# A change to a kernel

A Trainium2 kernel in Tile. Each change is traced through the code before it is run; then its result is given, and at the end why.

## The inputs

From the reference program:

~~~python
D_MODEL = 1024
BATCH = 1
SEQ = 1024
DEPTH = 2
N_META = 16
SB_HEAD_DIM = 64
SB_WIDTH = D_MODEL // 2
SB_HEADS = SB_WIDTH // SB_HEAD_DIM
SB_BLOCK = 128
S5_WIDTH = D_MODEL - SB_WIDTH
S5_GROUP = 16
S5_GROUPS = S5_WIDTH // S5_GROUP
S5_STATE = 64
DN_HEAD_DIM = 128
DN_WIDTH = D_MODEL
DN_HEADS = DN_WIDTH // DN_HEAD_DIM
DN_CONV = 4
DN_CHUNK = 64
D_FF = 4 * D_MODEL
N_EVEN = (DEPTH + 1) // 2
N_ODD = DEPTH // 2
EPS = 1e-6
kernel_name = 'hybrid_stickbreak_s5_gated_deltanet'
_first_inputs = setup_inputs
_narrow_inputs = setup_inputs
~~~

The reference program's inputs, by name, type and shape:

~~~text
x: float32 [1, 1024, 1024]
meta_tokens: float32 [16, 1024]
pre_mix_norm: float32 [2, 1024]
post_mix_norm: float32 [2, 1024]
pre_mlp_norm: float32 [2, 1024]
post_mlp_norm: float32 [2, 1024]
mlp_w1: float32 [2, 1024, 4096]
mlp_w2: float32 [2, 4096, 1024]
w_in_even: float32 [1, 1024, 2048]
w_out_even: float32 [1, 1024, 1024]
sb_out_norm: float32 [1, 512]
s5_lambda_re: float32 [1, 32, 64]
s5_lambda_im: float32 [1, 32, 64]
s5_log_dt: float32 [1, 32]
s5_b_re: float32 [1, 32, 64, 16]
s5_b_im: float32 [1, 32, 64, 16]
s5_c_re: float32 [1, 32, 16, 64]
s5_c_im: float32 [1, 32, 16, 64]
s5_d: float32 [1, 512]
s5_w_glu: float32 [1, 512, 512]
s5_b_glu: float32 [1, 512]
s5_out_norm: float32 [1, 512]
w_in_odd: float32 [1, 1024, 4112]
dn_conv_w: float32 [1, 4, 3072]
dn_a_log: float32 [1, 8]
dn_dt_bias: float32 [1, 8]
dn_out_norm: float32 [1, 128]
w_out_odd: float32 [1, 1024, 1024]
~~~

## The kernel

This version passes the check below. Parts that the changes do not touch are left out, as marked.

~~~python
import math
import numpy as np
import concourse.bacc as _bacc
import concourse.bass as bass
import concourse.tile as _tile
from concourse import mybir
from concourse.bass_utils import run_bass_kernel_spmd
F32 = mybir.dt.float32
F32R = mybir.dt.float32r
BF16 = mybir.dt.bfloat16
I32 = mybir.dt.int32
AF = mybir.ActivationFunctionType
ALU = mybir.AluOpType
AX = mybir.AxisListType
NT = 1040
D = 1024
SLOT = 1048
EPS = 1e-6
CH = ((0, 352), (352, 344), (696, 344))
CH2 = ((16, 344), (360, 344), (704, 336))
TT = ((0, 16),) + tuple((16 + 128 * i, 128) for i in range(8))
NC8 = NT // 8
CH3 = ((16, 384), (400, 384), (784, 256))
G_PREMIX, G_POSTMIX, G_PREMLP, G_POSTMLP = 0, 16, 32, 48
G_SB, G_S5, G_D, G_BGLU, G_DN, G_CONV = 64, 68, 72, 76, 80, 81
G_N = G_CONV + 96
C_ID, C_ONE, C_TRI, C_MSK, C_MT = 0, 128, 256, 384, 512
C_N = 640
TWO_PI = 2 * math.pi
CW1 = 6.28125
CW2 = 2029.0 / 2 ** 20
CW3 = TWO_PI - CW1 - CW2
L2H = 0.693359375
L2L = math.log(2.0) - L2H
MAGIC = 12582912.0
WAIT = "wait"
def f(ap):
    return ap.bitcast(F32)
class Net:
    def __init__(self, nc, tc, io, dbg, sb, ps, dr):
        self.nc, self.tc, self.io, self.dbg = nc, tc, io, dbg
        self.sb, self.ps, self.dr = sb, ps, dr
        self.bg, self.busy, self.count, self.period = [], False, 0, 1
        self.done, self.wide, self.clock = set(), False, 0.0
    def step(self, strand):
        self.busy, was = True, self.busy
        going = False
        while strand:
            try:
                going = next(strand[0]) is not WAIT
                break
            except StopIteration:
                strand.pop(0)
        self.busy = was
        return going
    def tick(self, n=1):
        if self.busy:
            return
        if self.wide:
            for _ in range(n):
                for s in list(self.bg):
                    self.step(s)
            return
        idle = 0
        while n > 0 and idle < len(self.bg):
            s = self.bg.pop(0)
            self.bg.append(s)
            idle += 1
            if self.step(s):
                n -= 1
                idle = 0
    def wait_for(self, *names):
        while not self.done.issuperset(names):
            yield WAIT
    def task(self, gen, name):
        yield from gen
        self.done.add(name)
    def until(self, name, strand=None):
        while name not in self.done:
            if strand is None or not self.step(strand):
                self.clock += 0.5
                self.tick()
    def beat(self):
        self.count += 1
        if self.count >= self.period and not self.busy:
            self.count = 0
            self.tick()
    @staticmethod
    def rest(n):
        for _ in range(n):
            yield
    def pause(self, us):
        t = self.clock + us
        while self.clock < t:
            yield WAIT
    def finish(self):
        while any(self.bg):
            self.clock += 1.0
            self.tick()
    def tap(self, name, ap):
        if self.dbg is not None and name in self.dbg:
            o = self.nc.dram_tensor("dbg_" + name, tuple(ap.shape), F32, kind="ExternalOutput").ap()
            self.nc.gpsimd.dma_start(o, ap)
    def slot(self, name, dt=F32):
        return self.sb.tile([128, SLOT], dt, tag="r4", name=name, bufs=NSLOT)
    def tmp(self, name, dt=F32):
        return self.sb.tile([128, 512], dt, tag="tmp", name=name, bufs=NTMP)
    def small(self, shape, name, dt=F32, bufs=2):
        return self.sp.tile(list(shape), dt, tag=name, name=name, bufs=bufs)
    def mm(self):
        return self.ps.tile([128, 512], F32, tag="mm", name="mm", bufs=3)
    def tr(self):
        return self.ps.tile([128, 512], F32, tag="tr", name="tr", bufs=3)
    def ax(self):
        return self.ps.tile([128, 512], F32, tag="ax", name="ax", bufs=2)
    def raw(self):
        return self.sb.tile([128, NT], F32, tag="wraw", name="wraw", bufs=2)
    def weight(self, src, n=1024, spare=False, fast=False):
        nc = self.nc
        raw = self.raw()
        nc.sync.dma_start(raw[:, :n], src)
        if spare:
            hi, lo = self.slot("whi", F32R), self.slot("wlo", F32R)
        else:
            hi = self.sb.tile([128, 1024], F32R, tag="whi", name="whi", bufs=4)
            lo = self.sb.tile([128, 1024], F32R, tag="wlo", name="wlo", bufs=4)
        if fast and HA:
            nc.scalar.copy(hi[:, :n], raw[:, :n])
        else:
            nc.vector.tensor_copy(hi[:, :n], raw[:, :n])
        (nc.vector if fast else nc.gpsimd).tensor_sub(lo[:, :n], raw[:, :n], f(hi[:, :n]))
        return hi, lo
    def unit(self, pt, kts, wap, rhs, o, n):
        nc = self.nc
        kts = list(kts)
        for i, k in enumerate(kts):
            wh, wl = wap(k)
            h, l = rhs(k)
            nc.tensor.matmul(pt, wh, h[:, o:o + n], start=i == 0, stop=False)
            nc.tensor.matmul(pt, wh, l[:, o:o + n], start=False, stop=False)
            nc.tensor.matmul(pt, wl, h[:, o:o + n], start=False, stop=i == len(kts) - 1)
            self.clock += n / 800
            self.beat()
    def gemm(self, mts, kts, wap, rhs, chunks, order, evac, hook=None):
        mts = list(mts)
        cs = range(len(chunks))
        todo = [(m, c) for m in mts for c in cs] if order == "m" else [(m, c) for c in cs for m in mts]
        for i, (m, c) in enumerate(todo):
            if order == "c" and i == len(mts) * (len(chunks) - 1) and hook is None:
                self.finish()
            o, n = chunks[c]
            pt = self.mm()
            self.unit(pt[:, :n], kts, lambda k: wap(m, k), rhs, o, n)
            evac(m, c, pt[:, :n])
            if hook is not None:
                hook(m, c)
    def rowscale(self, cols, n, nsub, invd):
        nc = self.nc
        sub = n // nsub
        pt = self.ax()
        for j in range(nsub):
            nc.tensor.matmul(pt[:sub, j:j + 1], cols(j, sub), self.ones[:, :1], start=True, stop=True)
        r = self.sb.tile([128, 4], F32, tag="rs_r", name="rs_r", bufs=2)
        nc.scalar.activation(r[:sub, :nsub], pt[:sub, :nsub], AF.Sqrt, bias=self.eps[:sub], scale=invd)
        nc.vector.reciprocal(r[:sub, :nsub], r[:sub, :nsub])
        return self.spread(r, sub, nsub)
    def spread(self, r, sub, nsub):
        nc = self.nc
        dg = self.tmp("diag")
        n = nsub * sub
        nc.vector.tensor_tensor(
            dg[:sub, :n].rearrange("p (j t) -> p j t", j=nsub),
            self.ident[:sub, :sub].unsqueeze(1).to_broadcast([sub, nsub, sub]),
            r[:sub, :nsub].unsqueeze(2).to_broadcast([sub, nsub, sub]),
            op=ALU.mult,
        )
        pb = self.ax()
        nc.tensor.matmul(pb[:, :n], self.ones[:sub, :], dg[:sub, :n], start=True, stop=True)
        return pb
    def split(self, hi, lo, src, gain=None, lo_eng=None):
        nc = self.nc
        if gain is None:
            nc.scalar.copy(hi, src)
            (lo_eng or nc.vector).tensor_sub(lo, src, f(hi))
        else:
            nc.scalar.activation(hi, src, AF.Copy, scale=gain)
            nc.vector.scalar_tensor_tensor(lo, src, gain, f(hi), op0=ALU.mult, op1=ALU.subtract)
    def norm_in(self, st, m, c, chunks, hsn, gcol):
        nc = self.nc
        o, n = chunks[c]
        if m == 0:
            nc.scalar.activation(st["ssq"][:, o:o + n], hsn, AF.Square)
        else:
            sq = self.tmp("sq")
            nc.scalar.activation(sq[:, :n], hsn, AF.Square)
            nc.gpsimd.tensor_add(st["ssq"][:, o:o + n], st["ssq"][:, o:o + n], sq[:, :n])
        self.split(st["hi"][m][:, o:o + n], st["lo"][m][:, o:o + n], hsn, gain=self.gains[:, gcol + m:gcol + m + 1])
    def norm_row(self, st, c, chunks):
        o, n = chunks[c]
        pb = self.rowscale(lambda j, sub: st["ssq"][:, o + j * sub:o + (j + 1) * sub], n, 4, 1.0 / D)
        self.nc.scalar.copy(st["rb"][:, o:o + n], pb[:, :n])
    def new_state(self):
        return {
            "hi": [self.slot("ahi", F32R) for _ in range(8)], "lo": [self.slot("alo", F32R) for _ in range(8)],
            "ssq": self.slot("ssq"), "rb": self.slot("rb"),
        }
    def pieces(self, src, c, chunks, eng, mid=None):
        o, n = chunks[c]
        per = SLOT // n
        out = []
        for j in range(0, 8, per):
            if mid is not None and j == 4:
                mid()
            x, w = self.slot("hs"), min(per, 8 - j)
            eng.dma_start(x[:, :w * n].rearrange("p (j t) -> p j t", j=w), src[:, j:j + w, o:o + n])
            out += [x[:, i * n:i * n + n] for i in range(w)]
        return out
    def first_norm(self):
        st = self.new_state()
        xs, self.w_u = [], {}
        def load(m):
            self.w_u[m] = self.weight(self.io["wine"][12 + m], fast=m < FU)
        fetch = lambda c, mid=None: xs.append(self.pieces(self.io["x0"], c, CH, self.nc.sync, mid))
        fetch(0, lambda: load(0))
        load(1)
        for m, x in enumerate(xs[0]):
            self.norm_in(st, m, 0, CH, x, G_PREMIX)
            if m == 6:
                fetch(1)
        self.norm_row(st, 0, CH)
        load(2)
        fetch(2)
        load(3)
        def rows():
            for c in (1, 2):
                for m, x in enumerate(xs[c]):
                    self.norm_in(st, m, c, CH, x, G_PREMIX)
                    yield
                self.norm_row(st, c, CH)
                self.done.add(("row", c))
                yield
        return st, rows()
    def residual(self, acc, ssq, reuse, gpost, hs_old, gpre, chunks):
        nc = self.nc
        last = len(chunks) - 1
        st = new = None
        if gpre is not None:
            st = {"hi": [self.slot("ahi", F32R) for _ in range(8)], "lo": reuse, "ssq": self.slot("ssq"), "rb": self.slot("rb")}
            new = self.dr.tile([128, 8, NT], F32, tag=f"hsd{self.uid()}", name="hsd", bufs=1)
        hs, pb = {}, {}
        def piece(c, m):
            o, n = chunks[c]
            if m == 0:
                pb[c] = self.rowscale(lambda j, sub: ssq[:, o + j * sub:o + (j + 1) * sub], n, 4, 1.0 / D)
            t, x = acc[m][:, o:o + n], hs[c][m]
            nc.vector.scalar_tensor_tensor(t, t, self.gains[:, gpost + m:gpost + m + 1], pb[c][:, :n], op0=ALU.mult, op1=ALU.mult)
            (nc.gpsimd if st is None and c == last and m % 3 == 1 else nc.vector).tensor_add(x, t, x)
            if st is None:
                nc.sync.dma_start(self.io["out"][m, :, o - 16:o - 16 + n], x)
            else:
                nc.sync.dma_start(new[:, m, o:o + n], x)
                self.norm_in(st, m, c, chunks, x, gpre)
                if m == 7 and c == last:
                    self.norm_row(st, c, chunks)
        def rest():
            yield from self.rest(R0)
            for m in range(8):
                if m == ROW:
                    self.norm_row(st, 1, chunks)
                piece(last, m)
                yield
        def hook(m, c):
            if m == 0:
                hs[c] = self.pieces(hs_old, c, chunks, nc.sync)
            if c > 0:
                piece(c - 1, m)
            if c == last and m == RM and st is not None:
                self.norm_row(st, 0, chunks)
            if c == last and m == 7:
                if st is None:
                    for m in range(8):
                        piece(c, m)
                else:
                    self.bg, self.period = [[rest()]], RP
        return st, new, hook
    _uid = 0
    def uid(self):
        Net._uid += 1
        return Net._uid
    def sq_acc(self, ssq, m, first, src, o, n):
        nc = self.nc
        if first:
            nc.scalar.activation(ssq[:, o:o + n], src, AF.Square)
        else:
            sq = self.tmp("sq")
            nc.scalar.activation(sq[:, :n], src, AF.Square)
            nc.gpsimd.tensor_add(ssq[:, o:o + n], ssq[:, o:o + n], sq[:, :n])
    def mlp_ahead(self, layer):
        self.w_up = {m: self.weight(self.io["w1"][layer, m], fast=FA >> m & 1) for m in range(4)}
    def mlp(self, layer, st, hs_d, chunks, gpre, ahead=None):
        nc = self.nc
        w1, w2 = self.io["w1"], self.io["w2"]
        hid = {}
        acc = None
        def up(ms, order):
            W = self.w_up if ms[0] == 0 else {m: self.weight(w1[layer, m]) for m in ms}
            def ev(m, c, pt):
                if m not in hid:
                    hid[m] = (self.slot("hh", F32R), self.slot("hl", F32R))
                o, n = chunks[c]
                t1, t2 = self.tmp("t1"), self.tmp("t2")
                nc.vector.scalar_tensor_tensor(t1[:, :n], pt, 0.0, st["rb"][:, o:o + n], op0=ALU.max, op1=ALU.mult)
                nc.scalar.activation(t2[:, :n], t1[:, :n], AF.Square)
                self.split(hid[m][0][:, o:o + n], hid[m][1][:, o:o + n], t2[:, :n])
            self.gemm(ms, range(8), lambda m, k: tuple(w[:, k * 128:(k + 1) * 128] for w in W[m]), lambda k: (st["hi"][k], st["lo"][k]), chunks, order, ev)
        def down(ks, last=False):
            first = ks[0] == 0
            W = {k: self.weight(w2[layer, k]) for k in ks}
            out, hook, ch = None, None, chunks
            if last:
                if ahead is None:
                    ch = CH3
                if ahead is not None:
                    ahead()
                ssq = self.slot("ssq_o")
                reuse = [t for k in ks for t in hid[k]]
                *out, hook = self.residual(acc, ssq, reuse, G_POSTMLP + 8 * layer, hs_d, gpre, ch)
            def ev(m, c, pt):
                o, n = ch[c]
                if first:
                    nc.scalar.copy(acc[m][:, o:o + n], pt)
                else:
                    nc.vector.tensor_add(acc[m][:, o:o + n], pt, acc[m][:, o:o + n])
                if last:
                    self.sq_acc(ssq, m, m == 0, acc[m][:, o:o + n], o, n)
            self.gemm(range(8), ks, lambda m, k: tuple(w[:, m * 128:(m + 1) * 128] for w in W[k]), lambda k: hid[k], ch, "c" if last else "m", ev, hook)
            for k in ks:
                del hid[k]
            return out
        up([0, 1, 2, 3], "c")
        acc = [self.slot("acc") for _ in range(8)]
        down([0, 1])
        up([4], "m")
        for g in range(1, 14):
            if g > 1:
                up([2 * g + 2], "m")
            down([2 * g, 2 * g + 1])
            up([2 * g + 3], "m")
        up([30], "m")
        up([31], "m")
        return down([28, 29, 30, 31], True)
    def exp_exact(self, out, x):
        nc = self.nc
        t = [self.small([128, 16], f"ee{i}", bufs=2) for i in range(4)]
        xc, k, r, p = t
        ki = self.small([128, 16], "eei", I32, bufs=2)
        v = nc.vector
        v.tensor_scalar(xc, x, -88.0, 88.0, op0=ALU.max, op1=ALU.min)
        v.tensor_scalar(k, xc, 1.0 / math.log(2.0), MAGIC, op0=ALU.mult, op1=ALU.add)
        v.tensor_scalar_add(k, k, -MAGIC)
        v.scalar_tensor_tensor(r, k, -L2H, xc, op0=ALU.mult, op1=ALU.add)
        v.scalar_tensor_tensor(r, k, -L2L, r, op0=ALU.mult, op1=ALU.add)
        v.tensor_scalar_mul(p, r, 1.0 / 5040)
        for c in (1.0 / 720, 1.0 / 120, 1.0 / 24, 1.0 / 6, 0.5, 1.0):
            v.scalar_tensor_tensor(p, p, c, r, op0=ALU.add, op1=ALU.mult)
        v.tensor_scalar_add(k, k, 127.0)
        v.tensor_copy(ki, k)
        v.tensor_scalar(ki, ki, 23, None, op0=ALU.logical_shift_left)
        v.scalar_tensor_tensor(out, p, 1.0, ki.bitcast(F32), op0=ALU.add, op1=ALU.mult)
    def s5_params(self):
        nc, v = self.nc, self.nc.vector
        sm = lambda n: self.small([128, 16], "s5" + n, bufs=1)
        lam = self.small([128, 48], "s5lam", bufs=1)
        nc.sync.dma_start(lam, self.io["s5lam"])
        bc = self.slot("s5bc")
        nc.sync.dma_start(bc[:, :1024], self.io["s5bc"])
        b_re, b_im, c_re, c_im = (bc[:, 256 * i:256 * i + 256].rearrange("p (j q) -> p j q", j=16) for i in range(4))
        li = lam[:, 16:32]
        lr, dt, mag, ang, t, k, cs, sn = (sm(n) for n in ("lr", "dt", "mag", "ang", "t", "k", "cs", "sn"))
        v.tensor_scalar_min(lr, lam[:, 0:16], -1e-4)
        self.exp_exact(dt, lam[:, 32:48])
        v.tensor_mul(t, lr, dt)
        self.exp_exact(mag, t)
        v.tensor_mul(ang, li, dt)
        v.tensor_scalar(k, ang, 1.0 / TWO_PI, MAGIC, op0=ALU.mult, op1=ALU.add)
        v.tensor_scalar_add(k, k, -MAGIC)
        for c in (CW1, CW2, CW3):
            v.scalar_tensor_tensor(ang, k, -c, ang, op0=ALU.mult, op1=ALU.add)
        v.tensor_scalar(ang, ang, -3.1415925, 3.1415925, op0=ALU.max, op1=ALU.min)
        nc.scalar.activation(sn, ang, AF.Sin)
        nc.scalar.activation(t, ang, AF.Sin, scale=0.5)
        v.tensor_mul(t, t, t)
        v.tensor_scalar(cs, t, -2.0, 1.0, op0=ALU.mult, op1=ALU.add)
        yield
        pr = self.small([128, 9, 16], "s5pr", bufs=1)
        pi = self.small([128, 9, 16], "s5pi", bufs=1)
        v.memset(pr[:, 0, :], 1.0)
        v.memset(pi[:, 0, :], 0.0)
        v.tensor_mul(pr[:, 1, :], mag, cs)
        v.tensor_mul(pi[:, 1, :], mag, sn)
        t2, t3 = self.small([128, 4, 16], "s5t2", bufs=1), self.small([128, 4, 16], "s5t3", bufs=1)
        for n in (1, 2, 4):
            m_r, m_i = (x[:, n:n + 1, :].to_broadcast([128, n, 16]) for x in (pr, pi))
            a_r, a_i = pr[:, 1:n + 1, :], pi[:, 1:n + 1, :]
            v.tensor_mul(t2[:, :n], a_r, m_r)
            v.tensor_mul(t3[:, :n], a_i, m_i)
            v.tensor_sub(pr[:, n + 1:2 * n + 1, :], t2[:, :n], t3[:, :n])
            v.tensor_mul(t2[:, :n], a_r, m_i)
            v.tensor_mul(t3[:, :n], a_i, m_r)
            v.tensor_add(pi[:, n + 1:2 * n + 1, :], t2[:, :n], t3[:, :n])
        yield
        m8 = sm("m8")
        v.tensor_mul(m8, mag, mag)
        v.tensor_mul(m8, m8, m8)
        v.tensor_mul(m8, m8, m8)
        wc = self.small([128, 11, 16], "s5wc", bufs=1)
        ws = self.small([128, 11, 16], "s5ws", bufs=1)
        v.tensor_copy(wc[:, 0], cs)
        v.tensor_copy(ws[:, 0], sn)
        for i in range(10):
            v.tensor_mul(t2[:, 0], wc[:, i], wc[:, i])
            v.tensor_mul(t3[:, 0], ws[:, i], ws[:, i])
            v.tensor_sub(wc[:, i + 1], t2[:, 0], t3[:, 0])
            v.scalar_tensor_tensor(ws[:, i + 1], wc[:, i], 2.0, ws[:, i], op0=ALU.mult, op1=ALU.mult)
        yield
        nr, cr, ci, den = (sm(n) for n in ("nr", "cr", "ci", "den"))
        v.tensor_mul(den, lr, lr)
        v.tensor_mul(t, li, li)
        v.tensor_add(den, den, t)
        v.reciprocal(den, den)
        v.tensor_scalar_add(nr, pr[:, 1], -1.0)
        v.tensor_mul(cr, nr, lr)
        v.tensor_mul(t, pi[:, 1], li)
        v.tensor_add(cr, cr, t)
        v.tensor_mul(cr, cr, den)
        v.tensor_mul(ci, pi[:, 1], lr)
        v.tensor_mul(t, nr, li)
        v.tensor_sub(ci, ci, t)
        v.tensor_mul(ci, ci, den)
        yield
        g = nc.gpsimd
        bb = self.slot("s5bb")
        bbr, bbi = (bb[:, 256 * i:256 * i + 256].rearrange("p (j q) -> p j q", j=16) for i in range(2))
        ncr, nci = (bb[:, 512 + 256 * i:768 + 256 * i].rearrange("p (j q) -> p j q", j=16) for i in range(2))
        x1 = self.tmp("s5x")
        x1 = x1[:, :256].rearrange("p (j q) -> p j q", j=16)
        wide = lambda x: x.unsqueeze(2).to_broadcast([128, 16, 16])
        g.tensor_mul(bbr, b_re, wide(cr))
        g.tensor_mul(x1, b_im, wide(ci))
        g.tensor_sub(bbr, bbr, x1)
        g.tensor_mul(bbi, b_im, wide(cr))
        g.tensor_mul(x1, b_re, wide(ci))
        g.tensor_add(bbi, bbi, x1)
        v.tensor_scalar_mul(ncr, c_re, -1.0)
        v.tensor_scalar_mul(nci, c_im, -1.0)
        self.s5 = dict(pr=pr, pi=pi, m8=m8, c_re=c_re, c_im=c_im, ncr=ncr, nci=nci, bbr=bbr, bbi=bbi, table=[], mats=[])
        self.done.add("params")
        for h in range(2):
            C, S = self.slot("s5cos"), self.slot("s5sin")
            c3, s3 = (x[:, :NT].rearrange("p (j c) -> p j c", j=8) for x in (C, S))
            v.memset(c3[:, :, 0:1], 1.0)
            v.memset(s3[:, :, 0:1], 0.0)
            n, i = 1, 3
            while n < NC8:
                k2 = min(n, NC8 - n)
                m_r, m_i = (x[:, i, 8 * h:8 * h + 8].unsqueeze(2).to_broadcast([128, 8, k2]) for x in (wc, ws))
                y1, y2 = self.tmp("s5y1"), self.tmp("s5y2")
                y1, y2 = (x[:, :8 * k2].rearrange("p (j c) -> p j c", j=8) for x in (y1, y2))
                a_r, a_i = c3[:, :, :k2], s3[:, :, :k2]
                v.tensor_mul(y1, a_r, m_r)
                v.tensor_mul(y2, a_i, m_i)
                v.tensor_sub(c3[:, :, n:n + k2], y1, y2)
                y1, y2 = self.tmp("s5y1"), self.tmp("s5y2")
                y1, y2 = (x[:, :8 * k2].rearrange("p (j c) -> p j c", j=8) for x in (y1, y2))
                v.tensor_mul(y1, a_r, m_i)
                v.tensor_mul(y2, a_i, m_r)
                v.tensor_add(s3[:, :, n:n + k2], y1, y2)
                n, i = n + k2, i + 1
                yield
            for q in (2 * h, 2 * h + 1):
                a = 520 * (q % 2)
                d = self.dr.tile([128, NT], F32, tag=f"s5t{q}", name="s5t", bufs=1)
                nc.sync.dma_start(d[:, 0:520], C[:, a:a + 520])
                nc.sync.dma_start(d[:, 520:NT], S[:, a:a + 520])
                self.s5["table"].append(d)
                self.done.add(("T", q))
    def s5_mats(self, q):
        nc, g, P = self.nc, self.nc.gpsimd, self.s5
        js = slice(4 * q, 4 * q + 4)
        sh = [128, 4, 8, 16]
        over_t = lambda x: x[:, js, :].unsqueeze(2).to_broadcast(sh)
        mo, mi = self.slot("s5mo"), self.slot("s5mi")
        view = lambda x: x.rearrange("p (j t q) -> p j t q", j=4, t=8)
        moR, moI, miR, miI = view(mo[:, :512]), view(mo[:, 512:1024]), view(mi[:, :512]), view(mi[:, 512:1024])
        fwd = lambda x: x[:, 1:9, js].rearrange("p e j -> p j e").unsqueeze(3).to_broadcast(sh)
        bwd = lambda x: x[:, 0:8, js][:, ::-1, :].rearrange("p e j -> p j e").unsqueeze(3).to_broadcast(sh)
        def cross(out, a, b, c, d, op):
            t = self.tmp("s5c")
            t = view(t)
            g.tensor_mul(out, a, b)
            g.tensor_mul(t, c, d)
            g.tensor_tensor(out, out, t, op=op)
        yield
        cross(moR, over_t(P["c_re"]), fwd(P["pr"]), over_t(P["c_im"]), fwd(P["pi"]), ALU.subtract)
        yield from self.pause(TM1)
        cross(moI, over_t(P["ncr"]), fwd(P["pi"]), over_t(P["c_im"]), fwd(P["pr"]), ALU.subtract)
        yield from self.pause(TM1)
        cross(miR, over_t(P["bbr"]), bwd(P["pr"]), over_t(P["bbi"]), bwd(P["pi"]), ALU.subtract)
        yield from self.pause(TM1)
        cross(miI, over_t(P["bbr"]), bwd(P["pi"]), over_t(P["bbi"]), bwd(P["pr"]), ALU.add)
# ... lines 511 to 535 left out
        kd = self.dr.tile([16, 4, 2, 240], F32, tag=f"kd{q}", name="kd", bufs=1)
# ... lines 537 to 570 left out
    def s5_quarter(self, q, ud):
# ... lines 572 to 574 left out
        S = self.slot("s5S")
        sv = [S[:, 520 * i:520 * i + 520].rearrange("p (j c) -> p j c", j=4) for i in range(2)]
        for bank in ((0, 2, 4), (1, 3, 5), (6, 7)):
# ... lines 578 to 580 left out
            for r in range(2):
                if len(bank) == 3:
                    h = bank[0]
                    nc.scalar.copy(sv[r][64 * h:64 * h + 64, 0:3, :], pt[64 * r:64 * r + 64, :390].rearrange("p (j c) -> p j c", j=3))
# ... lines 585 to 590 left out
        def rotate(dst, src, sign):
            x0, x1 = (x[:, 520 * i:520 * i + 520].rearrange("p (j c) -> p j c", j=4) for i in range(2))
            v.tensor_mul(dst[0], src[0], cos)
            nc.gpsimd.tensor_mul(x0, src[1], sin)
            v.tensor_mul(dst[1], src[1], cos)
            nc.gpsimd.tensor_mul(x1, src[0], sin)
            v.tensor_tensor(dst[0], dst[0], x0, op=ALU.subtract if sign > 0 else ALU.add)
            v.tensor_tensor(dst[1], dst[1], x1, op=ALU.add if sign > 0 else ALU.subtract)
        Y = self.slot("s5Y")
# ... lines 600 to 611 left out
        for bank in ((0, 2, 4), (1, 3, 5), (6,), (7,)):
            pt = self.mm()
            for i, gl in enumerate(bank):
# ... lines 615 to 617 left out
                for r in range(2):
# ... lines 619 to 621 left out
                    )
            w, b0 = len(bank), bank[0]
            nc.scalar.copy(
                y8[:, :NT].rearrange("p (g c) -> p g c", g=8)[:, b0:b0 + 2 * w - 1:2, :], pt[:, :NC8 * w].rearrange("p (g c) -> p g c", g=w)
# ... lines 626 to 629 left out
        yd = self.dr.tile([128, NT], F32, tag=f"yd{q}", name="yd", bufs=1)
# ... lines 631 to 648 left out
    def glu(self):
        nc = self.nc
        W = [self.weight(self.io["wglu"][i]) for i in range(2)]
# ... lines 652 to 659 left out
        def ev(m, c, pt):
            o, n = CH[c]
            t = self.tmp("sg")
            nc.scalar.activation(t[:, :n], pt, AF.Sigmoid, bias=self.gains[:, G_BGLU + m:G_BGLU + m + 1])
            nc.vector.tensor_mul(hact[m][:, o:o + n], hact[m][:, o:o + n], t[:, :n])
            self.sq_acc(ssq, m, m == 0, hact[m][:, o:o + n], o, n)
# ... lines 666 to 675 left out
        self.acc0 = [self.dr.tile([128, NT], F32, tag=f"acc0{m}", name="acc0", bufs=1) for m in range(8)]
# ... lines 677 to 680 left out
    def normed(self, tiles, ssq, gcol, reuse=None):
        nc = self.nc
        hi, lo = reuse or ([self.slot("mh", F32R) for _ in tiles], [self.slot("ml", F32R) for _ in tiles])
        for o, n in CH:
            pb = self.rowscale(lambda j, sub: ssq[:, o + j * sub:o + (j + 1) * sub], n, 4, 1.0 / 512)
            for m, x in enumerate(tiles):
                t = x[:, o:o + n]
                nc.vector.scalar_tensor_tensor(t, t, self.gains[:, gcol + m:gcol + m + 1], pb[:, :n], op0=ALU.mult, op1=ALU.mult)
                self.split(hi[m][:, o:o + n], lo[m][:, o:o + n], t)
            yield
        return list(zip(hi, lo))
    def attention(self, qd, kd, vd, vd0):
        nc, v = self.nc, self.nc.vector
        def load_qk(p):
            out = []
            for src in (qd[p], kd[p]):
                raw = self.raw()
                nc.sync.dma_start(raw[:, :NT], src)
                h, l = self.slot("qkh", F32R), self.slot("qkl", F32R)
                self.split(h[:, :NT], l[:, :NT], raw[:, :NT])
                out += [h, l]
            return out
        def load_v(p):
# ... lines 704 to 710 left out
            V = []
# ... lines 712 to 717 left out
        def weights(qk, h, i, kp=None, sg=None):
            qh, ql, kh, kl = qk
            t0, n = TT[i]
            L = t0 + n
# ... lines 722 to 746 left out
        def later(item, depth=DEP):
            pend.append(item)
            while len(pend) > depth:
                pend.pop(0)()
        def outputs(p, pr, h, w, V, osb):
            blocks = [(kb, 0, 256) for kb in range(2 * pr + 2)] + [(2 * pr + 2, 128, 128)]
            groups = [blocks[:1]] + [blocks[x:x + 2] for x in range(1, len(blocks), 2)]
            av = []
            def group(gr):
# ... lines 756 to 774 left out
                def products():
                    first = not av
                    if first:
                        av.append(self.ax())
                    for kb, c0, cn, at in place:
                        a, o = V[h][kb], av[0][:, c0:c0 + cn]
                        nc.tensor.matmul(o, a, th[:kn, at:at + cn], start=first, stop=False, skip_group_check=True)
                        nc.tensor.matmul(o[:64], a[:, :64], tl[:kn, at:at + cn], start=False, stop=kb == 2 * pr + 2 or c0 == 256, skip_group_check=True)
                        first = False
# ... lines 784 to 787 left out
            def store():
                t0 = TT[2 * pr + 1][0]
                hp = slice(64 * h, 64 * h + 64)
                for t, c0, cn in ((t0, 0, 256), (0, 256, 16))[:2 if pr == 0 else 1]:
                    nc.scalar.copy(osb[hp, t:t + cn], av[0][0:64, c0:c0 + cn])
                    v.tensor_add(osb[hp, t:t + cn], av[0][64:128, c0:c0 + cn], osb[hp, t:t + cn])
                if pr == 3 and h == 1:
                    for o, n in CH:
                        self.sq_acc(self.ssq_sb, p, p == 0, osb[:, o:o + n], o, n)
            later(store, DST)
        units = [(p, pr, h) for p in range(4) for pr in range(4) for h in range(2)]
        qk, V, W, osb = {}, {}, {}, []
        for i in range(len(units) + AHEAD):
            if i < len(units):
                p, pr, h = units[i]
                if i == 0:
# ... lines 804 to 830 left out
    def mixer0(self, st, rows):
# ... lines 832 to 836 left out
        W = self.w_u
        wap = lambda m, k: tuple(w[:, k * 128:(k + 1) * 128] for w in W[m])
        def ev_u(m, c, p):
            o, n = CH[c]
            nc.vector.tensor_mul(
                us[m][:, :NT].rearrange("p (s c) -> p s c", s=8)[:, :, o // 8:(o + n) // 8],
                p.rearrange("p (c s) -> p s c", s=8), st["rb"][:, o:o + n].rearrange("p (c s) -> p s c", s=8),
            )
        self.bg, self.period = [[rows, self.s5_params()]], PU
        mats = [self.s5_mats(q) for q in range(4)]
        self.gemm(range(4), range(8), wap, rhs, CH, "c", ev_u, lambda m, c: self.until(("row", c + 1), self.bg[0]) if m == 3 and c < 2 else None)
        self.until("params", self.bg[0])
        self.period = PERIOD
        for m in range(4):
            d = self.dr.tile([128, NT], F32, tag=f"ud{m}", name="ud", bufs=1)
# ... lines 852 to 861 left out
        WV = [self.weight(io["wv"][i], spare=i < WS, fast=FV) for i in range(4)]
# ... lines 863 to 865 left out
        vd = self.dr.tile([8, 128, 512], F32, tag="vd", name="vd", bufs=1)
        vd0 = self.dr.tile([16, 512], F32, tag="vd0", name="vd0", bufs=1)
# ... lines 868 to 880 left out
        qd, kd = [], []
        self.period = PERQ
        tiles = [(off + p, dst) for p in range(4) for off, dst in ((0, qd), (4, kd))]
        nxt = self.weight(io["wine"][0], fast=FV)
        for i, (t, dst) in enumerate(tiles):
# ... lines 886 to 888 left out
            d = self.dr.tile([128, NT], F32, tag=f"qkd{t}", name="qkd", bufs=1)
            def ev(m, c, pp):
                o, n = CH[c]
                t = self.tmp("qs")
                nc.vector.tensor_mul(t[:, :n], pp, st["rb"][:, o:o + n])
                nc.sync.dma_start(d[:, o:o + n], t[:, :n])
# ... lines 895 to 900 left out
        W = self.out_weights(io["woute"], range(4), SP)
# ... lines 902 to 913 left out
    def out_block(self, acc, w, ks, rhs, first, chunks, W=()):
        nc = self.nc
        W = dict(enumerate(W))
        W.update({k: self.weight(w[k]) for k in ks if k not in W})
        for m in range(8):
            for o, n in chunks:
                pt = self.mm()
                self.unit(pt[:, :n], ks, lambda k: tuple(x[:, m * 128:(m + 1) * 128] for x in W[k]), rhs, o, n)
# ... lines 922 to 930 left out
    def out_weights(self, w, ks, spare=1):
        return {k: self.weight(w[k], spare=i < spare) for i, k in enumerate(ks)}
    def out_last(self, acc, W, ks, rhs, chunks, gpost, hs_d, gpre, ahead):
        nc = self.nc
        ahead()
        ssq = self.slot("ssq_o")
        reuse = [t for k in ks for t in rhs(k)]
        st, hs, hook = self.residual(acc, ssq, reuse, gpost, hs_d, gpre, chunks)
        def ev(m, c, pt):
            o, n = chunks[c]
            nc.vector.tensor_add(acc[m][:, o:o + n], pt, acc[m][:, o:o + n])
            self.sq_acc(ssq, m, m == 0, acc[m][:, o:o + n], o, n)
        self.gemm(range(8), ks, lambda m, k: tuple(x[:, m * 128:(m + 1) * 128] for x in W[k]), rhs, chunks, "c", ev, hook)
        return st, hs
    def run(self, gen):
        for _ in gen:
            self.tick()
    def token_col(self, pt, cols):
        for i, (t0, n) in enumerate(TT):
            self.nc.tensor.matmul(pt[:n, i:i + 1], cols(t0, n), self.ones[:, :1], start=True, stop=True)
    def gates(self, st, rc):
# ... lines 952 to 1012 left out
        d8 = self.dr.tile([8, 8, 128], F32, tag="grow8", name="grow8", bufs=1)
        d0 = self.dr.tile([8, 16], F32, tag="grow0", name="grow0", bufs=1)
# ... lines 1015 to 1017 left out
        e8 = self.dr.tile([8, 8, 128], F32, tag="gexp8", name="gexp8", bufs=1)
# ... lines 1019 to 1021 left out
    def mixer1_ahead(self):
        self.w_conv = {t: self.weight(self.io["wino"][t], spare=i < 1, fast=FB >> i & 1) for i, t in enumerate((8, 9, 10, 11))}
    def take(self, t):
        w = self.w_conv.pop(t)
        i = self.order.index(t) + 1
        if i < len(self.order):
            self.w_conv[self.order[i]] = self.weight(self.io["wino"][self.order[i]])
        return w
    def conv_in(self, st, tiles, order, hook=None):
        nc = self.nc
        W = dict(self.w_conv) if len(tiles) == 4 else {t: self.take(t) for t in tiles}
# ... lines 1033 to 1036 left out
        def ev(t, c, pt):
            o, n = CH[c]
            nc.vector.tensor_mul(xs[t][:, 8 + o:8 + o + n], pt, st["rb"][:, o:o + n])
# ... lines 1040 to 1055 left out
    def spill(self, ap, name):
        d = self.dr.tile([128, ap.shape[1]], F32, tag=f"{name}{self.uid()}", name=name, bufs=1)
        self.nc.sync.dma_start(d, ap)
        return d
    def fetch(self, d, name):
        t = self.slot(name)
        self.nc.sync.dma_start(t[:, :d.shape[1]], d)
        return t
# ... lines 1064 to 1078 left out
    def keys(self, h, xk, H):
# ... lines 1080 to 1087 left out
        ktd = self.dr.tile([128, 1024], F32, tag=f"ktd{h}", name="ktd", bufs=1)
# ... lines 1089 to 1111 left out
        H["k0"] = self.dr.tile([16, 128], F32, tag=f"k0d{h}", name="k0d", bufs=1)
# ... lines 1113 to 1192 left out
    def solve_heads(self, half, Hs):
        nc, v = self.nc, self.nc.vector
        N, U = self.slot("sN"), self.slot("sU")
# ... lines 1196 to 1198 left out
        ud = self.dr.tile([4, 8, 4, 32, 32], F32, tag=f"ublk{half}", name="ublk", bufs=1)
        nc.sync.dma_start(ud.rearrange("h c b j i -> (h c b) (j i)"), U[:, :1024])
        T = N
        nc.gpsimd.tensor_copy(T[:, :1024].rearrange("p (i j) -> p j i", i=32), U[:, :1024].rearrange("p (j i) -> p j i", j=32))
        td = self.dr.tile([4, 8, 4, 32, 32], F32, tag=f"tblk{half}", name="tblk", bufs=1)
# ... lines 1204 to 1206 left out
    def solve_first(self):
        nc = self.nc
        N0, U0 = self.tmp("N0"), self.tmp("U0")
        nc.sync.dma_start(N0[:8, :256], self.nblk0.rearrange("h j i -> h (j i)"))
        yield
        yield from self.solve(8, 16, N0, U0, nc.gpsimd if SVE >> 2 & 1 else nc.vector)
        u0d = self.dr.tile([8, 16, 16], F32, tag="u0d", name="u0d", bufs=1)
        nc.sync.dma_start(u0d.rearrange("h j i -> h (j i)"), U0[:8, :256])
        yield
        yield
        self.u0 = self.small([16, 128], "u0", bufs=1)
        nc.sync.dma_start(self.u0.rearrange("j (h i) -> j h i", h=8), u0d.rearrange("h j i -> j h i"))
    def combine(self, H):
# ... lines 1220 to 1223 left out
        U, T = self.slot("U"), self.slot("T")
# ... lines 1225 to 1237 left out
        X = self.tmp("X")
# ... lines 1239 to 1258 left out
        X = self.tmp("X")
# ... lines 1260 to 1288 left out
    def chain_load(self, H, half):
        out = {}
        for pair in (("U", "kT"), ("kt", "in"), ("qT",)):
            t = self.slot("ch")
            for i, n in enumerate(pair):
                a = 512 * half + (16 if n == "kT" else 0)
                out[n] = t[:, 512 * i:512 * i + 512]
                self.nc.sync.dma_start(out[n], H[n][:, a:a + 512])
        return out
    def chain(self, h, Hs):
        nc, v, G = self.nc, self.nc.vector, self.dg
        H = Hs[h]
        T = {0: H.pop("ahead", None) or self.chain_load(H, 0)}
# ... lines 1302 to 1306 left out
        S = None
        po = None
        for c, (t0, n) in enumerate(TT):
# ... lines 1310 to 1344 left out
            S = S2
# ... lines 1346 to 1348 left out
    def gate_in(self, h, st, H):
        nc, v = self.nc, self.nc.vector
        W = self.take(24 + h)
        z = H["z"] = self.slot("z")
        def ev(m, c, pp):
            a, n = CH2[c]
            v.tensor_mul(z[:, a - 16:a - 16 + n], pp, st["rb"][:, a:a + n])
            nc.scalar.activation(z[:, a - 16:a - 16 + n], z[:, a - 16:a - 16 + n], AF.Silu)
        self.gemm([0], range(8), lambda m, k: tuple(w[:, k * 128:(k + 1) * 128] for w in W), lambda k: (st["hi"][k], st["lo"][k]), CH2, "m", ev)
    def gated(self, h, H):
        nc, v, o, z = self.nc, self.nc.vector, H["o"], H["z"]
# ... lines 1360 to 1384 left out
    def mixer1(self, st, hs):
# ... lines 1386 to 1389 left out
        def begin(m, c):
            if (m, c) != (11, 1):
                return
            self.finish()
            pt = self.tr()
            v.memset(pt[:, :9], 1.0)
            self.token_col(pt, lambda t0, n: st["ssq"][:, t0:t0 + n])
            rc = self.small([128, 9], "rcol")
            nc.scalar.activation(rc, pt[:, :9], AF.Sqrt, bias=self.eps, scale=1.0 / D)
            v.reciprocal(rc, rc)
            self.gates(st, rc)
            self.bg, self.period = [[self.decays(Hs)]], DB
        xs = self.conv_in(st, [8, 9, 10, 11], "c", begin)
        self.take(11)
        self.nblk = [self.dr.tile([4, 8, 4, 32, 32], F32, tag=f"nblk{i}", name="nblk", bufs=1) for i in range(2)]
        self.nblk0 = self.dr.tile([8, 16, 16], F32, tag="nblk0", name="nblk0", bufs=1)
        def prepare(heads):
            for h in heads:
                yield from self.wait_for(("x", 8 + h), ("d", h))
                yield from self.task(self.keys(h, xs.pop(8 + h), Hs[h]), ("k", h))
            if 0 in heads:
                yield from self.wait_for(*(("k", h) for h in range(8)))
                nc.scalar.activation(self.nk, self.nk, AF.Sqrt)
                self.done.add("nk")
                yield from self.solve_first()
            for h in heads:
                yield from self.wait_for(("x", h))
                yield from self.task(self.queries(h, xs.pop(h), Hs[h]), ("q", h))
        def solves():
            for half in range(2):
                yield from self.wait_for(("k", 4 * half + 3))
                yield from self.task(self.solve_heads(half, Hs), ("s", half))
        def combines():
            for h in range(8):
                yield from self.wait_for(("s", h // 4))
                yield from self.rest(4)
                yield from self.task(self.combine(Hs[h]), ("U", h))
        two = [prepare(range(0, 8, 2))], [prepare(range(1, 8, 2))]
        self.bg, self.period = self.bg + [two[0], two[1], [solves()], [combines()]], P1
        for i, t in enumerate([12, 13, 14, 15] + list(range(8))):
            if 1 <= i:
# ... lines 1431 to 1433 left out
        def inputs(h):
            vs.update(self.conv_in(st, [16 + h], "m"))
        def chains():
            for h in range(8):
                yield from self.wait_for(("q", h), ("U", h), ("v", h))
                yield from self.task(self.chain(h, Hs), ("c", h))
        def sides():
            yield from self.wait_for("nk")
            yield from self.task(self.values(0, vs.pop(16), Hs[0]), ("v", 0))
            for h in range(8):
                if h < 7:
                    yield from self.wait_for(("V", h + 1))
                    yield from self.task(self.values(h + 1, vs.pop(17 + h), Hs[h + 1]), ("v", h + 1))
                yield from self.wait_for(("c", h), ("Z", h))
                yield from self.task(self.gated(h, Hs[h]), ("g", h))
        mg, wo = {}, self.io["wouto"]
        rhs = mg.get
        def merges(hs):
            for h in hs:
                yield from self.wait_for(("g", h))
                t = self.fetch(Hs[h]["mg"], "mgf")
                yield
                hi, lo = self.slot("mh", F32R), self.slot("ml", F32R)
                self.split(hi[:, 16:NT], lo[:, 16:NT], t[:, :1024])
                mg[h] = (hi, lo)
                self.done.add(("m", h))
                yield
# ... lines 1461 to 1464 left out
        self.until(("q", 7), two[1])
        self.period, self.wide = P2, W2
        self.bg += [[chains()], [sides()]]
        for h in range(8):
# ... lines 1469 to 1474 left out
            if h == 7:
                W = [self.weight(wo[k]) for k in range(3)]
# ... lines 1477 to 1481 left out
        self.until(("m", 3))
        self.period, self.wide = P3, W3
        self.run(self.out_block(acc, wo, range(4), rhs, True, CH2, W))
        self.finish()
        self.wide = False
        W = self.out_weights(wo, range(4, 8))
        return self.out_last(acc, W, range(4, 8), rhs, CH2, G_POSTMIX + 8, hs, G_PREMLP + 8, lambda: self.mlp_ahead(1))
NSLOT, NTMP, AHEAD = 33, 10, 4
ROW, RP, R0 = 1, 5, 2
FA, FB = 14, 14
RM = 4
HA = 1
GP = 0
KA, DR, DB = 1, 2, 3
PM = 130
# ... lines 1497 to 1500 left out
DEP, DST = 2, 3
FV = 0
FU, PU = 2, 2
LQ, LV, TR = 0, 0, 0
PERIOD, TG, TU, TM1, TM2, TQ1, TQ2, TQ3, TQ4 = 2, 0, 4, 3, 10, 5, 8, 3, 3
P1, P2, P3 = 4, 2, 2
PERIOD = 2
TG = 0
TU = 4
# ... lines 1510 to 1515 left out
TR = 0
LQ = 0
LV = 1
FV = 1
PM = 168
AHEAD = 4
HOLD = 6
H1 = 3
H2 = 2
DEP = 2
DST = 4
G1 = 0
G2 = 1
MW, SP, GL, PERQ, TW, OD, WS = 4, 1, 15, 2, 1, 1, 2
# ... lines 1530 to 1538 left out
DR = 3
DB = 2
PERIOD = 2
PERQ = 2
TG = 0
TU = 4
TW = 1
OD = -1
# ... lines 1547 to 1552 left out
TR = 0
LQ = 0
LV = 1
FV = 0
PM = 340
AHEAD = 4
HOLD = 10
H1 = 3
H2 = 2
DEP = 2
DST = 5
G1 = 0
G2 = 0
MW = 4
SP = 1
GL = 5
PU = 2
WS = 2
J1, J2, J3, J4, J5 = 5.0, 1.5, 2.5, 5.0, 3.0
P1 = 4
P2 = 1
P3 = 3
C1 = 0.8
C2 = 0.8
C3 = 0.4
CL1 = 3
CL2 = 7
DR = 3
DB = 4
J1 = 7.0
J2 = 1.5
J3 = 2.5
J4 = 5.0
J5 = 4.0
CT, SVE, CJ = 0, 0, 0
PERIOD = 2
PERQ = 2
TG = 0
TU = 4
TW = 1
OD = -1
TM1 = 2
TM2 = 10
TQ1 = 3
TQ2 = 9
TQ3 = 3
TQ4 = 4
TR = 0
LQ = 0
LV = 1
FV = 0
PM = 340
AHEAD = 4
HOLD = 10
H1 = 3
H2 = 2
DEP = 3
DST = 3
G1 = 0
G2 = 0
MW = 4
SP = 3
GL = 10
PU = 2
WS = 2
P1 = 4
P2 = 1
P3 = 3
C1 = 0.8
C2 = 0.8
C3 = 0.4
CL1 = 1
CL2 = 7
DR = 3
DB = 2
J1 = 7.0
J2 = 2.5
J3 = 1.5
J4 = 5.0
J5 = 4.0
CT = 0
R0 = 3
RP = 5
ROW = 1
RM = 5
FA = 15
FB = 15
FU = 2
PERIOD = 2
PERQ = 2
TG = 0
TU = 4
TW = 1
OD = -1
TM1 = 2
TM2 = 10
TQ1 = 3
TQ2 = 9
TQ3 = 3
TQ4 = 4
TR = 0
LQ = 0
LV = 1
FV = 0
PM = 340
AHEAD = 4
HOLD = 10
H1 = 3
H2 = 2
DEP = 3
DST = 3
G1 = 0
G2 = 0
MW = 4
SP = 3
GL = 10
PU = 2
WS = 2
P1 = 4
P2 = 1
P3 = 3
C1 = 0.8
C2 = 0.8
C3 = 0.4
CL1 = 2
CL2 = 7
DR = 2
DB = 4
J1 = 7.0
J2 = 2.5
J3 = 1.5
J4 = 5.0
J5 = 4.0
CT = 0
R0 = 3
RP = 5
ROW = 1
RM = 5
FA = 15
FB = 14
FU = 2
def build(shapes, dbg=None, stop=None):
    nc = _bacc.Bacc("TRN2", target_bir_lowering=False, num_devices=1)
    io = {n: nc.dram_tensor(n, tuple(s), F32, kind="ExternalInput").ap() for n, s in shapes.items()}
    io["out"] = nc.dram_tensor("out", (8, 128, 1024), F32, kind="ExternalOutput").ap()
    with _tile.TileContext(nc) as tc:
        with tc.tile_pool(name="sb", bufs=1) as sb, tc.tile_pool(name="ps", bufs=1, space=bass.MemoryType.PSUM) as ps, \
                tc.tile_pool(name="dr", bufs=1, space=bass.MemoryType.DRAM) as dr:
            run(Net(nc, tc, io, dbg, sb, ps, dr), stop)
    return nc
def run(N, stop):
    nc, sb, io = N.nc, N.sb, N.io
    cst = sb.tile([128, C_N], F32, tag="cst", name="cst", bufs=1)
    N.ident, N.ones = cst[:, C_ID:C_ID + 128], cst[:, C_ONE:C_ONE + 128]
    N.tri, N.msk = cst[:, C_TRI:C_TRI + 128], cst[:, C_MSK:C_MSK + 128]
    N.gains = sb.tile([128, G_N], F32, tag="gains", name="gains", bufs=1)
    nc.scalar.dma_start(N.gains, io["gains"])
    nc.scalar.dma_start(cst, io["cst"])
    N.eps = sb.tile([128, 1], F32, tag="eps", name="eps", bufs=1)
    nc.vector.memset(N.eps, EPS)
    N.idb = sb.tile([128, 128], BF16, tag="idb", name="idb", bufs=1)
    nc.vector.tensor_copy(N.idb, N.ident)
    N.mskb = sb.tile([128, 128], BF16, tag="mskb", name="mskb", bufs=1)
    nc.vector.tensor_copy(N.mskb, N.msk)
    N.mt = cst[:, C_MT:C_MT + 128]
    N.one_col = N.ones[:, :1]
    N.one_row = N.ones[:, :1].to_broadcast([128, NT])
    with N.tc.tile_pool(name="l0", bufs=1) as N.sp:
        st, hs = N.mixer0(*N.first_norm())
    for m in range(8):
        for c, (o, n) in enumerate(CH):
            N.tap("hsm0_%d_%d" % (m, c), hs[:, m, o:o + n])
    if stop == "mix0":
        return
    st, hs = N.mlp(0, st, hs, CH, G_PREMIX + 8, N.mixer1_ahead)
    if stop == "mlp0":
        return
    with N.tc.tile_pool(name="l1", bufs=1) as N.sp:
        st, hs = N.mixer1(st, hs)
    N.mlp(1, st, hs, CH2, None)
def relay_m(w):
    K, Nn = w.shape
    return np.ascontiguousarray(w.reshape(K // 128, 128, Nn // 128, 128).transpose(2, 1, 0, 3)).reshape(Nn // 128, 128, K)
def col(v):
    return np.asarray(v).reshape(-1, 128).T
def layout(inp):
    i = {k: np.asarray(v) for k, v in inp.items()}
    a = {}
    x0 = np.concatenate([i["meta_tokens"], i["x"][0]], 0)
    a["x0"] = x0.T.reshape(8, 128, NT).transpose(1, 0, 2)
    a["w1"] = np.stack([relay_m(w) for w in i["mlp_w1"]])
    a["w2"] = i["mlp_w2"].reshape(2, 32, 128, 1024)
    g = np.zeros((128, G_N), np.float32)
    for n, c in (("pre_mix_norm", G_PREMIX), ("post_mix_norm", G_POSTMIX), ("pre_mlp_norm", G_PREMLP), ("post_mlp_norm", G_POSTMLP)):
        g[:, c:c + 16] = col(i[n].reshape(-1))
    for n, c in (("sb_out_norm", G_SB), ("s5_out_norm", G_S5), ("s5_d", G_D), ("s5_b_glu", G_BGLU)):
        g[:, c:c + 4] = col(i[n].reshape(-1))
    g[:, G_DN:G_DN + 1] = col(i["dn_out_norm"].reshape(-1))
    g[:, G_CONV:] = i["dn_conv_w"][0].reshape(4, 24, 128).transpose(2, 1, 0).reshape(128, 96)
    a["gains"] = g
    wo = i["w_in_odd"][0]
    a["wino"] = relay_m(wo[:, :4096])
    a["wab"] = wo[:, 4096:].reshape(8, 128, 16).transpose(1, 0, 2).reshape(128, 128)
    a["adt"] = np.broadcast_to(np.concatenate([i["dn_a_log"][0], i["dn_dt_bias"][0]]), (128, 16))
    a["wouto"] = i["w_out_odd"][0].reshape(8, 128, 1024)
    we = i["w_in_even"][0]
    a["wine"] = relay_m(we)
    a["wv"] = we[:, 1024:1536].reshape(4, 2, 128, 512).transpose(0, 2, 1, 3).reshape(4, 128, 1024)
    a["woute"] = i["w_out_even"][0].reshape(8, 128, 1024)
    a["wglu"] = i["s5_w_glu"][0].reshape(2, 2, 128, 512).transpose(0, 2, 1, 3).reshape(2, 128, 1024)
    gn = lambda v: v.reshape(16, 2, 64, -1).transpose(1, 2, 0, 3).reshape(128, -1)
    ld = np.repeat(i["s5_log_dt"][0][:, None], 64, 1)
    a["s5lam"] = np.concatenate([gn(i["s5_lambda_re"][0]), gn(i["s5_lambda_im"][0]), gn(ld)], 1)
    a["s5bc"] = np.concatenate([gn(i["s5_b_re"][0]), gn(i["s5_b_im"][0]), gn(i["s5_c_re"][0].transpose(0, 2, 1)), gn(i["s5_c_im"][0].transpose(0, 2, 1))], 1)
    c = np.zeros((128, C_N), np.float32)
    p = np.arange(128)
    c[:, C_ID:C_ID + 128] = np.eye(128)
    c[:, C_ONE:C_ONE + 128] = 1
    c[:, C_TRI:C_TRI + 128] = p[:, None] <= p[None, :]
    c[:, C_MSK:C_MSK + 128] = np.where(p[None, :] >= p[:, None], -1e30, 0)
    c[:, C_MT:C_MT + 128] = np.where(p[None, :] < p[:, None], -1e30, 0)
    a["cst"] = c
    return {k: np.ascontiguousarray(v) for k, v in a.items()}
def kernel(**inputs):
    a = layout(inputs)
    nc = build({k: v.shape for k, v in a.items()})
    res = run_bass_kernel_spmd(nc, [a], core_ids=[0]).results
    out = np.asarray(res[0]["out"])
    return np.ascontiguousarray(out.reshape(D, 1024).T).reshape(1, 1024, D)
~~~

## The check

Each version is built for the chip and then run in the instruction-level simulator with its race detector on. The run must end, and the outputs must be finite and agree with the reference within bounds. A version can fail by a data race, a semaphore race, a deadlock, NaN or inf, wrong values, a read of memory that it has not written, or a refusal by the build. The simulator fills memory that was never written with NaN and refuses most reads of bytes that still belong to an earlier tile. Tile gives a tile its slot at its first write; tiles of one tag take their slots in the order in which the code first writes them, while other ready work may be reordered; a deadlock over slots is found when the kernel is built.

## Change 1, to the kernel above

~~~diff
--- before.py
+++ after.py
@@ -21,6 +21,7 @@
 TT = ((0, 16),) + tuple((16 + 128 * i, 128) for i in range(8))
 NC8 = NT // 8
 CH3 = ((16, 384), (400, 384), (784, 256))
+CH4 = ((16, 512), (528, 512))
 G_PREMIX, G_POSTMIX, G_PREMLP, G_POSTMLP = 0, 16, 32, 48
 G_SB, G_S5, G_D, G_BGLU, G_DN, G_CONV = 64, 68, 72, 76, 80, 81
 G_N = G_CONV + 96
@@ -337,6 +338,8 @@
             for k in ks:
                 del hid[k]
             return out
+        if len(chunks) == 2:
+            self.period = 2
         up([0, 1, 2, 3], "c")
         acc = [self.slot("acc") for _ in range(8)]
         down([0, 1])
@@ -1729,7 +1732,7 @@
         return
     with N.tc.tile_pool(name="l1", bufs=1) as N.sp:
         st, hs = N.mixer1(st, hs)
-    N.mlp(1, st, hs, CH2, None)
+    N.mlp(1, st, hs, CH4, None)
 def relay_m(w):
     K, Nn = w.shape
     return np.ascontiguousarray(w.reshape(K // 128, 128, Nn // 128, 128).transpose(2, 1, 0, 3)).reshape(Nn // 128, 128, K)
~~~

### Trace

1. The diff, hunk by hunk.
   - Constants: adds `CH4 = ((16, 512), (528, 512))`, two chunks over columns 16..1040.
   - `mlp`: sets `self.period = 2` when `len(chunks) == 2`, before `up([0, 1, 2, 3], "c")`. It touches the pacing of `self.bg` only.
   - `run`: layer 1 gets CH4 for CH2. This touches `mm` PSUM tiles, `tmp` tiles t1/t2, column ranges of `st["hi"]`, `st["lo"]`, `st["rb"]`, `hid` and `acc`.

2. Do sizes fit? `mm` and `tmp` are [128, 512] F32, so n = 512 fills one exactly. That is 2048 bytes, one PSUM bank. The Trainium skill's PSUM page allows one matmul output up to 512 fp32 in one bank. The last column is 528 + 512 = 1040, inside SLOT 1048. Closed.

3. Is `rowscale` ever called with n = 512 or two chunks? In the final `down`, `ahead is None` selects `ch = CH3`, and `residual` gets that. Its sub-blocks are 384/4 = 96 and 256/4 = 64, as before. Accumulators were filled for 16..1040 by the two CH4 chunks, so CH3 reads covered columns. Closed.

4. Who else sees a chunk count of two? Layer 0 passes CH, length 3, so its period is unchanged. Layer 1 alone takes period 2.

5. What is in `st` when layer 1 starts? It comes from `out_last(..., CH2, ...)`, so its norm was made in chunks (16,344), (360,344), (704,336). The hook runs `piece(c - 1, m)` during c = 1 and c = 2. Thus hi/lo for CH2 chunks 0 and 1, columns 16..704, are written for all eight m. With RM = 5, `norm_row(st, 0, chunks)` has written rb[16:360]. At (7, 2) the hook sets `self.bg, self.period = [[rest()]], RP`. Still owed are `norm_row(st, 1)`, all pieces of chunk 2, and `norm_row(st, 2)`.

6. Are the matmul inputs of the first new unit written? Unit (m 0, c 0) reads h and l over 16..528. Step 5 covers 16..704, so these reads are good.

7. Is rb[16:528] written when `ev(0, 0)` reads it? The line is `scalar_tensor_tensor(t1[:, :n], pt, 0.0, st["rb"][:, o:o + n], ...)` with o = 16, n = 512. Columns 360..528 come only from `norm_row(st, 1)`, inside `rest()` at `m == ROW`. The last assignments give R0 = 3, ROW = 1.
   - next 1, 2, 3: yields of `self.rest(3)`.
   - next 4: m = 0, `piece(last, 0)`, yield.
   - next 5: m = 1, `norm_row(st, 1)`.

8. How many nexts occur before `ev(0, 0)`? `unit` calls `beat` once per k, so 8 beats. The carried count matters: period was P3 = 3 during `out_last`, so count enters at 0, 1 or 2.
   - count 0: ticks at beats 2, 4, 6, 8, total 4.
   - count 1: beats 1, 3, 5, 7, total 4.
   - count 2: beats 1, 3, 5, 7, total 4.
   `wide` was set False, and `bg` holds one strand, so each tick makes one next. Four nexts reach `piece(last, 0)` and stop.

9. Could anything else advance the strand? The `finish()` in `gemm` fires at i == 4 * (2 - 1) = 4, before unit (0, 1), after all of chunk 0. Between the hook and this gemm there is only the pool exit and `self.w_up`, already loaded; neither ticks. So `ev(0, 0)` is emitted with rb[360:528] unwritten. The dependency tracker orders the later write after this read, so it cannot help.

10. What do those bytes hold? `rb` is `self.slot("rb")`, tag r4, one of 33 slots reused throughout, first written by `norm_row(st, 0)` for 344 columns. Columns 360..528 therefore belong to an earlier tenant, or were never written.

11. Remaining evacuations: `ev(1, 0)` follows 8 nexts and finds rb[360:704] written. Chunk 1, columns 528..1040, comes after `finish()`, so hi, lo and rb are complete. In the old code chunk 0 read only rb[16:360], which is why it needed no more.

12. Weighing: sizes, CH3 use, hi/lo coverage and chunk 1 all close. One fault stands and depends on emission order only, so every schedule meets it: the first layer-1 evacuation reads 168 columns of `st["rb"]` one next too early. The forecast is a read of bytes this tile has not written, ahead of any NaN or wrong value downstream.

Verdict before the run: it reads memory that it has not written, or goes out of bounds (chance of passing: 3 in 100).

### Result

The version read memory that it had not written, or went out of bounds.

~~~text
RuntimeError: Attempt to read data for sbuf tensor rb_20652 (id: 2188) accessed memory that's potentially conflicting with
  - whi_20596 (line 106, 
~~~

## Trying a fix

Step 9 found this fault. The refused read of `rb_20652` is the layer-1 evacuation over columns 16..528; `whi_20596` (line 106) is likely the earlier `spare` weight in that `r4` slot. The message is cut there. `norm_row(st, 1)` needs five nexts; period 2 gives four.

~~~diff
--- before.py
+++ after.py
@@ -340,5 +340,5 @@
             return out
         if len(chunks) == 2:
-            self.period = 2
+            self.period = 1
         up([0, 1, 2, 3], "c")
         acc = [self.slot("acc") for _ in range(8)]
~~~

Period 1 gives eight nexts in the first unit, whatever count is carried in, so the fifth writes rb[360:704] before `ev(0, 0)`. The strand ends at or just after the eleventh, before `ev(1, 0)`. All chunk 2 pieces are then emitted earlier, so old `acc` slots are released sooner, and layer 0 is unchanged. The remaining risk is PSUM or slot pressure from the denser interleaving, or a fault of 512-column chunks that this read hid. Chance of passing: 89 in 100.

The patched version passed the check.

The run confirms that the patched version passes the check; it was not run on a chip. The patch cures the fault by emitting the row before its reader. It gives up the change's value 2, so five pieces of the last chunk enter the first unit instead of one. One `self.tick()` before `up([0, 1, 2, 3], "c")` would supply the missing next and keep period 2; no run tested that.

## Why change 1 failed

The deciding rule is the check's stated refusal to read bytes that still belong to an earlier tile. The passing kernel's first chunk 1 evacuation came after 40 beats, eight nexts at period `RP` = 5, so row 1 was already written.

By the code a chip would be harmed: the later write is ordered after the read, so stale bytes would scale those columns of hidden block 0 (not run).

The trace in hindsight. The forecast was right, and steps 7, 8 and 9, which decided it, hold. The result settles step 10's open choice between an earlier tenant and bytes never written: the message names an earlier tile. The patched version changes only the period and passes, which bears out the count of nexts, and no second fault showed. No deciding step rested on left-out lines.

To carry over. When chunks are widened for a consumer whose input is still being produced by a paced background generator, count the nexts made before each evacuation that reads it and compare them with the next by which every column it reads is written, using the producer's own chunk bounds.
